# A change to a kernel

A Trainium2 kernel in Tile for eight cores. Each change is traced through the code before it is run; then its result is given, and at the end why.

## The inputs

From the reference program:

~~~python
D_MODEL = 1024
BATCH = 1
SEQ = 256
DEPTH = 1
DEC_BATCH = 1
DEC_SEQ = 1024
PAST_LEN = 128
MIX_WIDTH = D_MODEL
ATTN_WIDTH = MIX_WIDTH // 2
CONV_WIDTH = MIX_WIDTH - ATTN_WIDTH
HEAD_DIM = 64
N_HEADS = ATTN_WIDTH // HEAD_DIM
DILATED_BRANCHES = ((128, 1), (512, 4), (2048, 16))
CONV_KERNEL = 31
D_FF = 2816
FFN_RESIDUAL_WEIGHT = 0.5
IN_PROJ_WIDTH = 3 * ATTN_WIDTH + 2 * CONV_WIDTH
RMS_EPS = 1e-6
LN_EPS = 1e-5
NEG_INF = -1e30
kernel_name = "hymba_longnet_conformer_encoder"
_drawn_inputs = setup_float32
def setup_float32(seed: int = 0) -> dict:
    key = jax.random.key(0)
    ks = jax.random.split(key, 24)
    f32 = jnp.float32
    def nrm(k, shape, scale):
        return jax.random.normal(k, shape, f32) * scale
    def gain(k, n):
        return 1.0 + 0.1 * jax.random.normal(k, (DEPTH, n), f32)
    return {
        "x_prompt": jax.random.normal(ks[0], (BATCH, SEQ, D_MODEL), f32),
        "x_sample": jax.random.normal(ks[1], (DEC_BATCH, DEC_SEQ, D_MODEL), f32),
        "ffn1_pre_g": gain(ks[2], D_MODEL),
        "ffn1_w_gu": nrm(ks[3], (DEPTH, D_MODEL, 2 * D_FF), D_MODEL ** -0.5),
        "ffn1_w_down": nrm(ks[4], (DEPTH, D_FF, D_MODEL), D_FF ** -0.5),
        "ffn1_post_g": gain(ks[5], D_MODEL),
        "mix_pre_g": gain(ks[6], D_MODEL),
        "w_in": nrm(ks[7], (DEPTH, D_MODEL, IN_PROJ_WIDTH), D_MODEL ** -0.5),
        "conv_w": nrm(ks[8], (DEPTH, CONV_KERNEL, 1, CONV_WIDTH), CONV_KERNEL ** -0.5),
        "conv_b": nrm(ks[9], (DEPTH, CONV_WIDTH), 0.02),
        "conv_ln_g": gain(ks[10], CONV_WIDTH),
        "conv_ln_b": nrm(ks[11], (DEPTH, CONV_WIDTH), 0.02),
        "w_out": nrm(ks[12], (DEPTH, MIX_WIDTH, D_MODEL), MIX_WIDTH ** -0.5),
        "mix_post_g": gain(ks[13], D_MODEL),
        "ffn2_pre_g": gain(ks[14], D_MODEL),
        "ffn2_w_gu": nrm(ks[15], (DEPTH, D_MODEL, 2 * D_FF), D_MODEL ** -0.5),
        "ffn2_w_down": nrm(ks[16], (DEPTH, D_FF, D_MODEL), D_FF ** -0.5),
        "ffn2_post_g": gain(ks[17], D_MODEL),
        "final_g": gain(ks[18], D_MODEL),
    }
def setup_float32(seed=0):
    import zlib
    import numpy as np
    out = dict(_drawn_inputs(seed))
    spreads = {}
    factors = {'conv_ln_b': 4.369}
    for name, (base, spread) in spreads.items():
        noise = np.random.default_rng([zlib.crc32(name.encode()), seed]).standard_normal(out[name].shape)
        drawn = base * np.exp(spread * noise) if base else spread * noise
        out[name] = __import__('jax').numpy.asarray(drawn.astype(out[name].dtype))
    for name, factor in factors.items():
        out[name] = (out[name] * factor).astype(out[name].dtype)
    return out
def setup_inputs():
    return {k: jnp.asarray(v).astype(jnp.bfloat16) for k, v in setup_float32(0).items()}
~~~

## The kernel

This version passes the check below. Parts that the changes do not touch are left out, as marked.

~~~python
import numpy as np
import ml_dtypes
import concourse.bass as bass
from concourse import mybir
from concourse.replica_groups import PhysicalAddress, get_dma_mask_from_physical, logical_to_physical_core_id
BF = mybir.dt.bfloat16
F32 = mybir.dt.float32
AF = mybir.ActivationFunctionType
ALU = mybir.AluOpType
AX = mybir.AxisListType
T = 160
TS = 128
TP = 32
NH = 8
GROUP = [list(range(8))]
def input_shard_spec():
    c = ("core_a", "core_b")
    return {"x_prompt": (None, c, None), "x_sample": (None, c, None), "ffn1_w_down": (None, "hbm", None)}
def _tables():
    bf = ml_dtypes.bfloat16
    neg = -1e30
    dtab = np.full((8, 128, 768), neg, np.float32)
# ... lines 23 to 44 left out
    ident = np.eye(128, dtype=np.float32).astype(bf)
# ... lines 46 to 48 left out
    return tab.reshape(8 * 128, 1792), ident, psl
def kernel(tc, ins, outs):
    with tc.manual_schedule(engines={mybir.EngineType.PE, mybir.EngineType.Activation}):
        _body(tc, ins, outs)
def _body(tc, ins, outs):
# ... lines 54 to 58 left out
    vd = nc.dram_tensor("vd", (10 * 128, 512), BF)
    vpd = nc.dram_tensor("vpd", (256, 512), BF)
    with tc.sbuf_pool(name="const", bufs=1) as cp, tc.sbuf_pool(name="wring", bufs=7) as wp, \
            tc.sbuf_pool(name="act", bufs=1) as ap, tc.sbuf_pool(name="work", bufs=2) as kp, \
            tc.psum_pool(name="ps", bufs=6) as ps, tc.psum_pool(name="pst", bufs=2) as pst:
        def ptile(name):
            return ps.tile([128, 512], F32, name="p_" + name, tag="p")
        def stile(name):
            return pst.tile([128, 512], F32, name="s_" + name, tag="s")
        def wtile(name):
            return wp.tile([128, 4096], BF, name=name, tag="w")
        nc.scalar.preload_act_table_set("natural_log_exp_and_others")
        pid_s = nc.sync.partition_id()
        mem = nc.sync.snap(pid_s % 2)
        x_1 = ap.tile([128, 1024], BF, name="x_1", tag="xo")
        x_2 = ap.tile([128, 1024], BF, name="x_2", tag="xq")
        x_3 = ap.tile([64, 1024], BF, name="x_3", tag="xp")
        xs, xpr = ins["x_sample"][0], ins["x_prompt"][0]
        ident = cp.tile([128, 128], BF, name="ident")
        vrow = cp.tile([128, 128], BF, name="vrow")
        crow = cp.tile([128, 128], BF, name="crow")
        psl = cp.tile([128, 2], F32, name="psl")
# ... lines 81 to 90 left out
        off = {}
# ... lines 92 to 110 left out
        def load_gu(wn, j):
            src = ins[wn][0].rearrange("(k p) n -> p k n", p=128)
            w = 512 if j < 5 else 256
            res = []
            for half in range(2):
                tv = wtile(f"{wn}_{j}_{half}")[:, :8 * w].rearrange("p (k n) -> p k n", k=8)
                c0 = half * 2816 + j * 512
                for k in range(0, 8, 4):
                    nc.sync.dma_start(out=tv[:, k:k + 4, :], in_=src[:, k:k + 4, c0:c0 + w])
                res.append(tv)
            return res
        def load_rows(wn, k0, n, ncol, tv=None):
            src = ins[wn][0].rearrange("(k p) n -> p k n", p=128)
            if tv is None:
                tv = wtile(f"{wn}_{k0}")[:, :n * ncol].rearrange("p (k n) -> p k n", k=n)
            for k in range(0, n, 2):
                m = min(2, n - k)
                nc.sync.dma_start(out=tv[:, k:k + m, :], in_=src[:, k0 + k:k0 + k + m, :])
            return [tv[:, k, :] for k in range(n)]
        def load_cols(wn, width, order):
            src = ins[wn][0].rearrange("(k p) n -> p k n", p=128)
            tiles = {}
            for c in order:
                tv = wtile(f"{wn}_{c}")[:, :8 * width].rearrange("p (k n) -> p k n", k=8)
                nc.sync.dma_start(out=tv, in_=src[:, :, c * width:(c + 1) * width])
                tiles[c] = tv
            return tiles
# ... lines 138 to 140 left out
        cdh = [ap.tile([128, 2, 31, 128], BF, name=f"cdiag{i}", tag=f"g16{'ab'[i]}") for i in range(2)]
        cdiag = [cdh[c // 2][:, c % 2] for c in range(4)]
        ones = cp.tile([128, 128], BF, name="ones")
        nc.vector.memset(ones[:], 1.0)
        eps = cp.tile([128, 2], F32, name="eps")
        nc.vector.memset(eps[:, 0:1], 1e-6)
        nc.vector.memset(eps[:, 1:2], 1e-5)
        g1 = cp.tile([128, 8], F32, name="g1")
# ... lines 149 to 151 left out
        hT = ap.tile([128, 8, 2 * T], BF, name="hT", tag="hT")
        xT = ap.tile([128, 8, T], F32, name="xT")
        sq0 = ap.tile([128, 8, 2 * T], BF, name="sq0", tag="ysb")
# ... lines 155 to 163 left out
        def rstd_row(sq_ap, nch, n, scale, e, name, tag="rstd", bufs=2, width=T):
            pp = stile(name)
            for k in range(nch):
                nc.tensor.matmul(pp[:, :n], lhsT=ones[:], rhs=sq_ap[:, k, :], start=(k == 0), stop=(k == nch - 1))
            r = kp.tile([128, width], F32, name="rstd", tag=tag, bufs=bufs)
            nc.scalar.activation(r[:, :n], pp[:, :n], AF.Ln, scale=scale, bias=eps[:, e:e + 1])
            nc.scalar.activation(r[:, :n], r[:, :n], AF.Exp, scale=-0.5)
            return r[:, :n]
        def rstd_col(sq_ap, n, name):
            pp = stile(name)
            for k in range(8):
                nc.tensor.matmul(pp[:n, 0:1], lhsT=sq_ap[:, k, :], rhs=ones[:, 0:1], start=(k == 0), stop=(k == 7))
            r = kp.tile([128, 1], F32, name="rcol", tag="rcol", bufs=3)
            nc.scalar.activation(r[:n], pp[:n, 0:1], AF.Ln, scale=1.0 / 1024, bias=eps[:n, 0:1])
            nc.scalar.activation(r[:n], r[:n], AF.Exp, scale=-0.5)
            return r
        act = ap.tile([128, 11, 2 * T], BF, name="act1", tag="big8")
        def swiglu_act(g, u, r, out, n):
            sg = kp.tile([128, 384], F32, name="sg", tag="sg")
            su = kp.tile([128, 384], F32, name="su", tag="su")
            nc.vector.tensor_tensor(sg[:, :n], g, r, ALU.mult)
            nc.scalar.activation(sg[:, :n], sg[:, :n], AF.Silu)
            nc.vector.tensor_tensor(su[:, :n], u, r, ALU.mult)
            nc.gpsimd.tensor_tensor(out, sg[:, :n], su[:, :n], ALU.mult)
        def gu1_mm(i):
            j, c = divmod(i, 4)
            pp = [ptile("g"), ptile("u")]
            for half in range(2):
                for k in range(8):
                    nc.tensor.matmul(pp[half][:, :2 * T], lhsT=gu1[j, half][:, k, c * 128:(c + 1) * 128], rhs=hT[:, k, :],
                                     start=(k == 0), stop=(k == 7))
            return pp
        def gu1_act(i, pp):
            swiglu_act(pp[0][:, :2 * T], pp[1][:, :2 * T], r0, act[:, i, :], 2 * T)
        pp_0 = gu1_mm(0)
        r0 = rstd_row(sq0, 8, 2 * T, 1.0 / 1024, 0, "r0", tag="r0", bufs=1, width=2 * T)
        gu1_act(0, pp_0)
        gu1_act(1, gu1_mm(1))
        vecs = cp.tile([128, 72], F32, name="vecs")
        cw = cp.tile([128, 124], BF, name="cw")
        pv = stile("vec")
        nc.tensor.transpose(pv[:].bitcast(BF)[:, :nvr], vrow[:nvr, :], ident[:nvr, :nvr])
        nc.vector.tensor_copy(vecs[:, :nvr], pv[:].bitcast(BF)[:, :nvr])
        pv2 = stile("cw")
        nc.tensor.transpose(pv2[:].bitcast(BF)[:, :124], crow[:124, :], ident[:124, :124])
        nc.vector.tensor_copy(cw[:], pv2[:].bitcast(BF)[:, :124])
        for hf in range(2):
            pt = stile("xr")
            pb = pt[:].bitcast(BF)
            for k in range(4):
# ... lines 214 to 216 left out
            nc.scalar.copy(xT[:, hf * 4:hf * 4 + 4, :], pb[:, :4 * T].rearrange("p (k t) -> p k t", k=4))
        def vec(name, c):
            return vecs[:, off[name] + c:off[name] + c + 1]
        hpost = cp.tile([128, 16], F32, name="hpost")
        nc.vector.tensor_scalar(hpost[:, :8], vecs[:, off["ffn1_post_g"]:off["ffn1_post_g"] + 8], 0.5, None, ALU.mult)
        nc.vector.tensor_scalar(hpost[:, 8:], vecs[:, off["ffn2_post_g"]:off["ffn2_post_g"] + 8], 0.5, None, ALU.mult)
        qcl = ap.tile([128, 4, 2, 516], BF, name="qcl", tag="hT")
        qw = ap.tile([128, 4, 2, 128], BF, name="qw")
        qp = ap.tile([128, 4, 2, 128], BF, name="qp")
        kT = ap.tile([128, 10, 4, T], BF, name="kT", tag="gat_a")
        ed = ap.tile([128, 10, 4, 60], BF, name="ed", tag="ed")
        zt = ap.tile([128, 512], BF, name="zt", tag="vs")
        idsl = cp.tile([128, NH, 128], BF, name="idsl")
        idp = cp.tile([128, 2, 128], BF, name="idp")
# ... lines 231 to 242 left out
        btab = cp.tile([128, 1792], BF, name="btab")
        nc.sync.dma_start(out=btab[:], in_=tab_d[bass.ds(pid_s * 128, 128), :])
        win = load_cols("w_in", 512, [4, 3, 1, 2, 0])
        for i in range(2, 11):
            gu1_act(i, gu1_mm(i))
            if i < 10:
                c, hf = divmod(i - 2, 2)
                t0, t1 = (0, 16) if hf == 0 else (16, 31)
                (nc.vector, nc.gpsimd)[hf].tensor_tensor(cdiag[c][:, t0:t1, :], ident[:].unsqueeze(1).to_broadcast([128, t1 - t0, 128]),
                                                         cw[:, t0 * 4 + c:t1 * 4:4].unsqueeze(2).to_broadcast([128, t1 - t0, 128]), ALU.mult)
        wout = load_rows("w_out", 0, 4, 1024) + load_rows("w_out", 4, 4, 1024)
        nc.scalar.preload_act_table_set("natural_log_exp_and_others")
        y_sb = ap.tile([128, 8, T], F32, name="y_sb", tag="ysb")
        def bc(r, m, n):
            return r.unsqueeze(1).to_broadcast([128, m, n])
        def both(out, a, b, op, split=5):
            nc.vector.tensor_tensor(out[:, :split, :], a[:, :split, :], b[:, :split, :], op)
            nc.gpsimd.tensor_tensor(out[:, split:, :], a[:, split:, :], b[:, split:, :], op)
        def gvec(name, n):
            return vecs[:, off[name]:off[name] + 8].unsqueeze(2).to_broadcast([128, 8, n])
        class Norm:
            def __init__(self, c0, n, gpost, gpre, hout, add=None):
                self.c0, self.n, self.gpre, self.hout, self.add = c0, n, gpre, hout, add
                self.cs = slice(c0, c0 + n)
                self.gp = gpost.unsqueeze(2).to_broadcast([128, 8, n])
                self.sq = kp.tile([128, 8, 128], BF, name="sqb", tag="sqb")[:, :, :n]
                self.yv = y_sb[:, :, self.cs]
            def evac(self, bank, o0, no):
                bv = bank[:, :no * self.n].rearrange("p (o t) -> p o t", o=no)
                os = slice(o0, o0 + no)
                if self.add is None:
                    nc.scalar.activation(self.sq[:, os, :], bv, AF.Square)
                    nc.vector.tensor_tensor(self.yv[:, os, :], bv, self.gp[:, os, :], ALU.mult)
                else:
                    nc.vector.tensor_tensor(self.yv[:, os, :], bv, self.add[:, os, :], ALU.add)
                    nc.scalar.activation(self.sq[:, os, :], self.yv[:, os, :], AF.Square)
                    nc.gpsimd.tensor_tensor(self.yv[:, os, :], self.yv[:, os, :], self.gp[:, os, :], ALU.mult)
            def st1(self):
                n, yv, xv = self.n, self.yv, xT[:, :, self.cs]
                r = bc(rstd_row(self.sq, 8, n, 1.0 / 1024, 0, "post"), 8, n)
                both(yv, yv, r, ALU.mult)
                both(xv, xv, yv, ALU.add)
                both(self.hout[:, :, self.cs], xv, gvec(self.gpre, n), ALU.mult)
                nc.scalar.activation(self.sq, xv, AF.Square)
            def row(self):
                self.r = rstd_row(self.sq, 8, self.n, 1.0 / 1024, 0, "pre", tag="rpre")
                return self.r
            def col(self):
                self.rc = rstd_col(self.sq, self.n, "prec")
                return self.rc
        def down(wk, srck, c0, n, o0, no, bank=None, ks=None, first=True, last=True):
            bank = bank or ptile("dn")
            ks = ks or range(len(wk))
            for o in range(no):
                for i, k in enumerate(ks):
                    nc.tensor.matmul(bank[:, o * n:(o + 1) * n], lhsT=wk[k][:, (o0 + o) * 128:(o0 + o + 1) * 128], rhs=srck(k)[:, c0:c0 + n],
                                     start=(first and i == 0 and (last or o == 0)), stop=(last and i == len(ks) - 1 and (first or o == no - 1)))
            return bank
        ysend_t = ap.tile([128, 8 * T], BF, name="ysend", tag="sqbuf")
        yr_t = ap.tile([128, 8 * T], BF, name="yr", tag="yr")
        def yblk(t, blk):
            return t[:, 8 * blk[0]:8 * (blk[0] + blk[1])].rearrange("p (o t) -> p o t", o=8)
        h2 = ap.tile([128, 8, T], BF, name="h2", tag="h")
        k_own = ap.tile([128, 4, T], BF, name="k_own")
        q_sb = ap.tile([128, 4, T], BF, name="q_sb")
        v_s = ap.tile([128, 512], BF, name="v_s", tag="vs")
        v_p = ap.tile([32, 512], BF, name="v_p")
        e_own = ap.tile([128, 4, 60], BF, name="e_own")
        glu_s = ap.tile([128, 4, 128], BF, name="glu_s")
        glu_b = ap.tile([128, 4, 5, 62], BF, name="glu_b")
        actk = lambda k: act[:, k, :]
        BA, BB = (0, 96), (96, 64)
        def peer(blk, b):
            c0, n = blk
            bank = down(dn1, actk, T + c0, n, 4 * b, 4)
            bv = bank[:, :4 * n].rearrange("p (o t) -> p o t", o=4)
            nc.scalar.copy(yblk(ysend_t, blk)[:, 4 * b:4 * b + 4, :], bv)
        def send(cc, si, blk):
            c0, n = blk
            for arm in tc.SwitchCoreId([mybir.EngineType.Pool], n=128):
                dst = logical_to_physical_core_id(arm.logical ^ 1)
                pa = PhysicalAddress.from_phys(dst)
                cc.remote_dma(yr_t[:, 8 * c0:8 * (c0 + n)], ysend_t[:, 8 * c0:8 * (c0 + n)], remote_sem=cc.sems[si], pid=pa.pnc, routing_id=pa.rid,
                              dma_engine_mask=get_dma_mask_from_physical(int(arm), dst))
            cc.wait_inc(cc.sems[si], 16, acquire=[yr_t[:, 8 * c0:8 * (c0 + n)]])
        def proj(wt, dst, blk):
            c0, n = blk
            for c in range(4):
                for k in range(8):
                    nc.tensor.matmul(dst[:, c * n:(c + 1) * n], lhsT=wt[:, k, c * 128:(c + 1) * 128], rhs=h2[:, k, c0:c0 + n],
                                     start=(k == 0), stop=(k == 7))
        def c4(t, n):
            return t[:, :4 * n].rearrange("p (c t) -> p c t", c=4)
        def sigmoid_tail(e):
            nc.vector.tensor_scalar(e, e, 1e37, 1.0, ALU.min, ALU.add)
            nc.scalar.activation(e, e, AF.Ln)
            nc.scalar.activation(e, e, AF.Exp, scale=-1.0)
        def gate_b(blk, r):
            n = blk[1]
            pb = ptile("gb")
            proj(win[4], pb, blk)
            eg = kp.tile([128, 384], F32, name="eg", tag="sg")
            nc.vector.tensor_tensor(c4(eg, n), c4(pb, n), bc(r, 4, n), ALU.mult)
            nc.scalar.activation(eg[:, :4 * n], eg[:, :4 * n], AF.Exp, scale=-1.0)
            sigmoid_tail(eg[:, :4 * n])
            return eg
        def gate_a(blk, r, eg, segs):
            n = blk[1]
            pa = ptile("ga")
            proj(win[3], pa, blk)
            ta = kp.tile([128, 384], F32, name="ta", tag="su")
            nc.vector.tensor_tensor(c4(ta, n), c4(pa, n), bc(r, 4, n), ALU.mult)
            for dst, a, b in segs:
                nc.vector.tensor_tensor(dst, c4(eg, n)[:, :, a:b], c4(ta, n)[:, :, a:b], ALU.mult)
        def keys(blk, r):
            c0, n = blk
            pk = ptile("k")
            proj(win[1], pk, blk)
            nc.vector.tensor_tensor(k_own[:, :, c0:c0 + n], c4(pk, n), bc(r, 4, n), ALU.mult)
        def queries(blk, r):
            c0, n = blk
            pq = ptile("q")
            proj(win[0], pq, blk)
            nc.vector.scalar_tensor_tensor(q_sb[:, :, c0:c0 + n], c4(pq, n), 0.125, bc(r, 4, n), ALU.mult, ALU.mult)
        def values(blk):
            c0, n = blk
            pv = ptile("v")
            for k in range(8):
                nc.tensor.matmul(pv[:n, :], lhsT=h2[:, k, c0:c0 + n], rhs=win[2][:, k, :], start=(k == 0), stop=(k == 7))
            return pv
        with tc.collective(replica_groups=GROUP, alternate_barrier_sems=True, shared_outs=[yr_t[:]], sems=2) as cc:
# ... lines 374 to 376 left out
            nA = Norm(*BA, hpost[:, 0:8], "mix_pre_g", h2, add=yblk(yr_t, BA))
            oa0 = down(dn1, actk, *BA, 0, 4)
            oa1 = down(dn1, actk, *BA, 4, 4)
            peer(BB, 0)
            nA.evac(oa0, 0, 4)
            nA.evac(oa1, 4, 4)
            peer(BB, 1)
            send(cc, 1, BB)
        nA.st1()
        nB = Norm(*BB, hpost[:, 0:8], "mix_pre_g", h2, add=yblk(yr_t, BB))
        ob0 = down(dn1, actk, *BB, 0, 4)
        ob1 = down(dn1, actk, *BB, 4, 4)
        rA = nA.row()
        cA = nA.col()
        nB.evac(ob0, 0, 4)
        nB.evac(ob1, 4, 4)
        egA = gate_b(BA, rA)
        nB.st1()
        gate_a(BA, rA, egA, [(glu_s[:, :, 0:96], 0, 96)])
        keys(BA, rA)
        rB = nB.row()
        cB = nB.col()
        pvA = values(BA)
        nc.scalar.activation(v_s[0:96, :], pvA[0:96, :], AF.Copy, scale=cA[0:96])
        nc.gpsimd.tensor_copy(e_own[:, :, 0:15], glu_s[:, :, 0:15])
        nc.gpsimd.tensor_copy(glu_b[:, :, 0, 15:62], glu_s[:, :, 0:47])
        nc.gpsimd.tensor_copy(glu_b[:, :, 1, :], glu_s[:, :, 17:79])
        egB = gate_b(BB, rB)
        gate_a(BB, rB, egB, [(glu_s[:, :, 96:128], 0, 32), (glu_b[:, :, 4, 15:47], 32, 64)])
        nc.vector.tensor_copy(e_own[:, :, 15:30], glu_s[:, :, 113:128])
        nc.vector.tensor_copy(e_own[:, :, 30:45], glu_b[:, :, 4, 15:30])
        nc.vector.tensor_copy(e_own[:, :, 45:60], glu_b[:, :, 4, 32:47])
        keys(BB, rB)
        pvB = values(BB)
        nc.scalar.activation(v_s[96:128, :], pvB[0:32, :], AF.Copy, scale=cB[0:32])
        nc.scalar.activation(v_p[:], pvB[32:64, :], AF.Copy, scale=cB[32:64])
        nc.vector.tensor_copy(glu_b[:, :, 2, :], glu_s[:, :, 49:111])
        nc.vector.tensor_copy(glu_b[:, :, 3, 0:47], glu_s[:, :, 81:128])
        vdm = vd[128:9 * 128, :]
        with tc.collective(replica_groups=GROUP, shared_outs=[kT[:, 1:9], vdm, vpd[:, :], ed[:, 1:9]], sems=4) as cc:
# ... lines 417 to 421 left out
            i3 = cc.remote_dma_broadcast_einops(vpd[:, :], v_p[:], remote_sem=cc.sems[2], repeat="R p f -> S (R p) f")
            cc.wait_inc(cc.sems[3], i4, acquire=[ed[:, 1:9]])
            cc.wait_inc(cc.sems[0], i1, acquire=[kT[:, 1:9]])
            cc.wait_inc(cc.sems[1], i2, acquire=[vdm])
            cc.wait_inc(cc.sems[2], i3, acquire=[vpd[:, :]])
        queries(BA, rA)
        queries(BB, rB)
        for c in range(4):
            for hf in range(2):
                rs = slice(64 * hf, 64 * hf + 64)
                nc.gpsimd.tensor_copy(qcl[rs, c, hf, :].rearrange("p (c k) -> p c k", k=129)[:, :, 0:128:4],
                                      q_sb[rs, c, :TS].rearrange("p (n c) -> p c n", c=4))
                nc.vector.tensor_copy(qw[rs, c, hf, :], q_sb[rs, c, :TS])
                hh = 2 * c + hf
                nc.vector.tensor_copy(qp[rs, c, hf, 32 * (hh % 4):32 * (hh % 4) + 32], q_sb[rs, c, TS:])
# ... lines 437 to 443 left out
        nc.vector.tensor_copy(glu_b[:, :, 4, 0:15], ed[:, bass.ds(pid_v, 1), :, 45:60].squeeze(1))
        nc.vector.tensor_copy(glu_b[:, :, 4, 47:62], ed[:, bass.ds(pid_v + 2, 1), :, 30:45].squeeze(1))
        kwin = ap.tile([128, 4, 128], BF, name="kwin")
        nc.vector.tensor_copy(kwin[:, :, 0:64], kT[:, bass.ds(pid_v + 2, 1), :, 0:64].squeeze(1))
        nc.vector.tensor_copy(kwin[:, :, 64:128], kT[:, bass.ds(pid_v, 1), :, 64:128].squeeze(1))
        vwin = ap.tile([128, 512], BF, name="vwin")
        vcl = ap.tile([128, 2, 4, 512], BF, name="vcl", tag="big8")
        vpt = ap.tile([128, 2, 512], BF, name="vpt", tag="xp")
# ... lines 452 to 455 left out
        oT = ap.tile([128, 4, T], BF, name="oT")
        c_sb = ap.tile([128, 4, T], F32, name="c_sb", tag="ed")
        c_bf = ap.tile([128, 4, T], BF, name="c_bf", tag="yr")
        def softmax(S, n):
            nm = kp.tile([128, 1], F32, name="nm", tag="nm", bufs=4)
            den = kp.tile([128, 1], F32, name="den", tag="den", bufs=4)
            nc.vector.tensor_reduce(nm[:], S[:, :n], AX.X, ALU.max, negate=True)
            P = kp.tile([128, 512], BF, name="P", tag="P", bufs=4)
            nc.scalar.activation(P[:, :n], S[:, :n], AF.Exp, bias=nm[:], accum_out=den[:])
            nc.vector.reciprocal(den[:], den[:])
            dg = kp.tile([128, 128], BF, name="dg", tag="dg", bufs=4)
            nc.vector.tensor_scalar(dg[:], ident[:], den[:], None, ALU.mult)
            return P, dg, n
        def transp(Pn):
            P, dg, n = Pn
            pt = ptile("pt")
            for b in range(n // 128):
                nc.tensor.matmul(pt[:, b * 128:(b + 1) * 128], lhsT=P[:, b * 128:(b + 1) * 128], rhs=dg[:], start=True, stop=True)
            PT = kp.tile([128, 512], BF, name="PT", tag="PT", bufs=7)
            nc.scalar.copy(PT[:, :n // 2], pt[:, :n // 2])
            nc.vector.tensor_copy(PT[:, n // 2:n], pt[:, n // 2:n])
            return PT
        def s_head(h):
            ch, hf = divmod(h, 2)
            S = ptile("S")
            nc.tensor.matmul(S[:], lhsT=idsl[:, h, :], rhs=btab[:, 0:512], start=True, stop=False)
            nc.tensor.matmul(S[:, 256:512], lhsT=ident[:], rhs=btab[:, 768:1024], start=False, stop=False)
            nc.tensor.matmul(S[:, 256:512], lhsT=ident[:], rhs=btab[:, 1280:1536], start=False, stop=False)
            nc.tensor.matmul(S[:, 0:128], lhsT=qw[:, ch, hf, :], rhs=k_own[:, ch, :TS], start=False, stop=False)
            nc.tensor.matmul(S[:, 128:256], lhsT=qw[:, ch, hf, :], rhs=kwin[:, ch, :], start=False, stop=False)
            for c in range(4):
                nc.tensor.matmul(S[:, 256:512].rearrange("p (r n) -> p r n", n=32), lhsT=qcl[:, ch, hf, c * 128:(c + 1) * 128],
                                 rhs=kT[:, 1:9, ch, c:128:4], start=False, stop=(c == 3))
            return softmax(S, 512)
        def s_prompt(t):
            S = ptile("Sp")
            nc.tensor.matmul(S[:, :256], lhsT=idp[:, t, :], rhs=btab[:, 512:768], start=True, stop=False)
            nc.tensor.matmul(S[:, :256], lhsT=ident[:], rhs=btab[:, 1024:1280], start=False, stop=False)
            nc.tensor.matmul(S[:, :256], lhsT=ident[:], rhs=btab[:, 1536:1792], start=False, stop=False)
            for g in range(4):
                h = 4 * t + g
                nc.tensor.matmul(S[:, :256].rearrange("p (r n) -> p r n", n=32), lhsT=qp[:, h // 2, h % 2, :],
                                 rhs=kT[:, 1:9, h // 2, TS:], start=False, stop=(g == 3))
            return softmax(S, 256)
        def pv_head(h, PT):
            ch, hf = divmod(h, 2)
            cs = slice(ch * 128, ch * 128 + 128)
            O = stile("O")
            nc.tensor.matmul(O[:, :TS], lhsT=v_s[:, cs], rhs=PT[:, 0:128], start=True, stop=False)
            nc.tensor.matmul(O[:, :TS], lhsT=vwin[:, cs], rhs=PT[:, 128:256], start=False, stop=False)
            for b in range(2):
                for c in range(4):
                    nc.tensor.matmul(O[:, c:TS:4], lhsT=vcl[:, b, c, cs], rhs=PT[:, 256 + 128 * b + c:384 + 128 * b:4],
                                     start=False, stop=(b == 1 and c == 3))
            rs = slice(64 * hf, 64 * hf + 64)
            nc.vector.tensor_copy(oT[rs, ch, :TS], O[rs, :TS])
        def pv_prompt(t, PT):
            O = stile("Op")
            for g in range(4):
                h = 4 * t + g
                for b in range(2):
                    nc.tensor.matmul(O[:, g * 32:(g + 1) * 32], lhsT=vpt[:, b, (h // 2) * 128:(h // 2 + 1) * 128],
                                     rhs=PT[:, b * 128 + g * 32:b * 128 + (g + 1) * 32], start=(b == 0), stop=(b == 1))
            for hf in range(2):
                rs = slice(64 * hf, 64 * hf + 64)
                nc.vector.tensor_copy(oT[rs, 2 * t:2 * t + 2, TS:], O[rs, :128].rearrange("p (a b i) -> p a b i", b=2, i=32)[:, :, hf, :])
        def conv(c):
            pc = ptile("cv")
            for t in range(31):
                nc.tensor.matmul(pc[:, :T].rearrange("p (b n) -> p b n", n=32), lhsT=cdiag[c][:, t, :], rhs=glu_b[:, c, :, t:t + 32],
                                 start=(t == 0), stop=(t == 30))
            nc.scalar.activation(c_sb[:, c, :], pc[:, :T], AF.Identity, bias=vec("conv_b", c))
            nc.vector.tensor_scalar(c_bf[:, c, :], pc[:, :T], vec("conv_b", c), None, ALU.add)
        def ln_mean():
            pm = stile("mu")
            for k in range(4):
                nc.tensor.matmul(pm[:, :T], lhsT=ones[:], rhs=c_bf[:, k, :], start=(k == 0), stop=(k == 3))
            mu = kp.tile([128, T], F32, name="mu", tag="rstd")
            nc.scalar.mul(mu[:], pm[:, :T], 1.0 / 512)
            nc.vector.tensor_tensor(c_sb[:], c_sb[:], bc(mu[:], 4, T), ALU.subtract)
            nc.scalar.activation(c_bf[:], c_sb[:], AF.Square)
        cT = ap.tile([128, 4, T], BF, name="cT")
        def ln_var():
            r = rstd_row(c_bf, 4, T, 1.0 / 512, 1, "ln")
            nc.vector.tensor_tensor(c_sb[:], c_sb[:], bc(r, 4, T), ALU.mult)
            for c in range(4):
                nc.gpsimd.tensor_scalar(c_sb[:, c, :], c_sb[:, c, :], vec("conv_ln_g", c), vec("conv_ln_b", c), ALU.mult, ALU.add)
            ce = ap.tile([128, 4, T], F32, name="ce", tag="sqbuf")
            nc.scalar.activation(ce[:], c_sb[:], AF.Exp, scale=-1.0)
            sigmoid_tail(ce[:])
            nc.vector.tensor_tensor(cT[:], c_sb[:], ce[:], ALU.mult)
        P, PT = {}, {}
        def do(seq):
            for item in seq.split():
                kind, i = item[0], int(item[1:])
                if kind == "c":
                    conv(i)
                elif kind == "s":
                    P[i] = s_head(i) if i < 8 else s_prompt(i - 8)
                elif kind == "t":
                    PT[i] = transp(P[i])
                elif kind == "v":
                    pv_head(i, PT[i]) if i < 8 else pv_prompt(i - 8, PT[i])
                elif kind == "m":
                    ln_mean()
                else:
                    ln_var()
        msrc = lambda k: oT[:, k, :] if k < 4 else cT[:, k - 4, :]
        gm = vecs[:, off["mix_post_g"]:off["mix_post_g"] + 8]
        h3 = ap.tile([128, 8, T], BF, name="h3", tag="h")
        SA, SB = (0, 128), (128, 32)
        do("c0 c1 s0 c2 s1 s2 c3 s3 t0 m0 s4 t1 s5 t2 r0 s6 t3 s7 t4 v0 t5 v1 t6 v2 t7")
        dh = [ap.tile([128, 8, 1024], BF, name=f"dn2_{i}", tag=f"g16{'ab'[i]}") for i in range(2)]
        dn2 = load_rows("ffn2_w_down", 0, 8, 1024, dh[0]) + load_rows("ffn2_w_down", 8, 8, 1024, dh[1])
# ... lines 570 to 575 left out
        do("v3 s8 v4 v5 s9 v6 v7")
        nA = Norm(*SA, gm, "ffn2_pre_g", h3)
# ... lines 578 to 581 left out
        do("t8 t9")
        nA.st1()
        do("v8 v9")
        nB = Norm(*SB, gm, "ffn2_pre_g", h3)
        wb = down(wout, msrc, *SB, 0, 8)
        nB.evac(wb, 0, 8)
        rA = nA.row()
        nB.st1()
        act2 = ap.tile([128, 22, T], BF, name="act2", tag="big8")
        r2 = kp.tile([128, T], F32, name="r2", tag="r2", bufs=1)
        def gu2_mm(i, c0, n):
            j, c = divmod(i, 4)
            pp = ptile("gu")
            for half in range(2):
                for k in range(8):
                    nc.tensor.matmul(pp[:, half * n:(half + 1) * n], lhsT=gu2[j, half][:, k, c * 128:(c + 1) * 128],
                                     rhs=h3[:, k, c0:c0 + n], start=(k == 0), stop=(k == 7))
            return pp
        def gu2_act(i, c0, n, pp):
            swiglu_act(pp[:, :n], pp[:, n:2 * n], r2[:, c0:c0 + n], act2[:, i, c0:c0 + n], n)
        nc.vector.tensor_copy(r2[:, :128], rA)
        pA = [gu2_mm(i, *SA) for i in range(3)]
        rB = nB.row()
        nc.vector.tensor_copy(r2[:, 128:], rB)
# ... lines 606 to 612 left out
        oF = ap.tile([128, 8, T], BF, name="oF", tag="h")
        all_a = ap.tile([96, 8, 1024], BF, name="all_a", tag="gat_a")
        all_b = ap.tile([64, 8, 1024], BF, name="all_b", tag="hT")
        o_a = ap.tile([96, 1024], BF, name="o_a", tag="xo")
        o_b = ap.tile([64, 1024], BF, name="o_b", tag="xq")
        act2k = lambda k: act2[:, k, :]
        g2p = hpost[:, 8:16]
        def emit(blk, dst, rc):
            c0, n = blk
            pt = stile("ot")
            pb = pt[:].bitcast(BF)
            for k in range(8):
                nc.tensor.transpose(pb[:n, k * 128:(k + 1) * 128], oF[:, k, c0:c0 + n], ident[:])
            nc.scalar.activation(dst[:, :512], pb[:n, :512], AF.Copy, scale=rc[:n])
            nc.vector.tensor_scalar(dst[:, 512:], pb[:n, 512:], rc[:n], None, ALU.mult)
        nA = Norm(*BA, g2p, "final_g", oF)
        for b in range(2):
            nA.evac(down(dn2, act2k, *BA, 4 * b, 4), 4 * b, 4)
        nB = Norm(*BB, g2p, "final_g", oF)
        b0 = down(dn2, act2k, *BB, 0, 4)
        nA.st1()
        nB.evac(b0, 0, 4)
        b1 = down(dn2, act2k, *BB, 4, 4)
        nB.evac(b1, 4, 4)
        emit(BA, o_a, nA.col())
        nB.st1()
        emit(BB, o_b, nB.col())
        with tc.collective(replica_groups=GROUP, shared_outs=[all_a[:], all_b[:]], sems=2) as cc:
            for i, (dst, src) in enumerate(((all_a, o_a), (all_b, o_b))):
                inc = cc.remote_dma_broadcast_einops(dst[:], src[:], remote_sem=cc.sems[i], repeat="R p f -> S p R f")
                cc.wait_inc(cc.sems[i], inc, acquire=[dst[:]])
        osv = outs[1][0].rearrange("(r p) f -> p r f", p=128)
        nc.sync.dma_start(out=osv[0:96], in_=all_a[:])
        nc.sync.dma_start(out=osv[96:128], in_=all_b[0:32])
        nc.scalar.dma_start(out=outs[0][0].rearrange("(r p) f -> p r f", p=32), in_=all_b[32:64])
~~~

## The check

Each version is built for the chip and then run in the instruction-level simulator with its race detector on. The run must end, and the outputs must be finite and agree with the reference within bounds. A version can fail by a data race, a semaphore race, a deadlock, NaN or inf, wrong values, a read of memory that it has not written, or a refusal by the build. The simulator fills memory that was never written with NaN and refuses most reads of bytes that still belong to an earlier tile. Tile gives a tile its slot at its first write; tiles of one tag take their slots in the order in which the code first writes them, while other ready work may be reordered; a deadlock over slots is found when the kernel is built.

## Change 1, to the kernel above

~~~diff
--- before.py
+++ after.py
@@ -75,8 +75,8 @@
         x_3 = ap.tile([64, 1024], BF, name="x_3", tag="xp")
         xs, xpr = ins["x_sample"][0], ins["x_prompt"][0]
         ident = cp.tile([128, 128], BF, name="ident")
-        vrow = cp.tile([128, 128], BF, name="vrow")
-        crow = cp.tile([128, 128], BF, name="crow")
+        vrow = ap.tile([128, 128], BF, name="vrow", tag="vwin")
+        crow = ap.tile([128, 128], BF, name="crow", tag="kwin")
         psl = cp.tile([128, 2], F32, name="psl")
         nc.sync.dma_start(out=x_1[:], in_=xs[bass.ds(mem * 128, 128), :])
         nc.sync.dma_start(out=x_2[32:128, :], in_=xs[bass.ds(128 - mem * 128, 96), :])
@@ -184,7 +184,7 @@
             nc.vector.tensor_tensor(sg[:, :n], g, r, ALU.mult)
             nc.scalar.activation(sg[:, :n], sg[:, :n], AF.Silu)
             nc.vector.tensor_tensor(su[:, :n], u, r, ALU.mult)
-            nc.gpsimd.tensor_tensor(out, sg[:, :n], su[:, :n], ALU.mult)
+            nc.vector.tensor_tensor(out, sg[:, :n], su[:, :n], ALU.mult)
         def gu1_mm(i):
             j, c = divmod(i, 4)
             pp = [ptile("g"), ptile("u")]
@@ -201,12 +201,14 @@
         gu1_act(1, gu1_mm(1))
         vecs = cp.tile([128, 72], F32, name="vecs")
         cw = cp.tile([128, 124], BF, name="cw")
+        cwf = cp.tile([128, 124], F32, name="cwf")
         pv = stile("vec")
         nc.tensor.transpose(pv[:].bitcast(BF)[:, :nvr], vrow[:nvr, :], ident[:nvr, :nvr])
         nc.vector.tensor_copy(vecs[:, :nvr], pv[:].bitcast(BF)[:, :nvr])
         pv2 = stile("cw")
         nc.tensor.transpose(pv2[:].bitcast(BF)[:, :124], crow[:124, :], ident[:124, :124])
         nc.vector.tensor_copy(cw[:], pv2[:].bitcast(BF)[:, :124])
+        nc.vector.tensor_copy(cwf[:], cw[:])
         for hf in range(2):
             pt = stile("xr")
             pb = pt[:].bitcast(BF)
@@ -247,9 +249,11 @@
             gu1_act(i, gu1_mm(i))
             if i < 10:
                 c, hf = divmod(i - 2, 2)
-                t0, t1 = (0, 16) if hf == 0 else (16, 31)
-                (nc.vector, nc.gpsimd)[hf].tensor_tensor(cdiag[c][:, t0:t1, :], ident[:].unsqueeze(1).to_broadcast([128, t1 - t0, 128]),
-                                                         cw[:, t0 * 4 + c:t1 * 4:4].unsqueeze(2).to_broadcast([128, t1 - t0, 128]), ALU.mult)
+                if hf == 0:
+                    nc.gpsimd.tensor_tensor(cdiag[c][:, 0:14, :], ident[:].unsqueeze(1).to_broadcast([128, 14, 128]),
+                                            cw[:, c:56:4].unsqueeze(2).to_broadcast([128, 14, 128]), ALU.mult)
+                for t in range(14 + 9 * hf, 23 + 8 * hf):
+                    nc.scalar.activation(cdiag[c][:, t, :], ident[:], AF.Copy, scale=cwf[:, t * 4 + c:t * 4 + c + 1])
         wout = load_rows("w_out", 0, 4, 1024) + load_rows("w_out", 4, 4, 1024)
         nc.scalar.preload_act_table_set("natural_log_exp_and_others")
         y_sb = ap.tile([128, 8, T], F32, name="y_sb", tag="ysb")
@@ -290,12 +294,12 @@
             def col(self):
                 self.rc = rstd_col(self.sq, self.n, "prec")
                 return self.rc
-        def down(wk, srck, c0, n, o0, no, bank=None, ks=None, first=True, last=True):
+        def down(wk, srck, c0, n, o0, no, bank=None, ks=None, first=True, last=True, at=0):
             bank = bank or ptile("dn")
             ks = ks or range(len(wk))
             for o in range(no):
                 for i, k in enumerate(ks):
-                    nc.tensor.matmul(bank[:, o * n:(o + 1) * n], lhsT=wk[k][:, (o0 + o) * 128:(o0 + o + 1) * 128], rhs=srck(k)[:, c0:c0 + n],
+                    nc.tensor.matmul(bank[:, (at + o) * n:(at + o + 1) * n], lhsT=wk[k][:, (o0 + o) * 128:(o0 + o + 1) * 128], rhs=srck(k)[:, c0:c0 + n],
                                      start=(first and i == 0 and (last or o == 0)), stop=(last and i == len(ks) - 1 and (first or o == no - 1)))
             return bank
         ysend_t = ap.tile([128, 8 * T], BF, name="ysend", tag="sqbuf")
@@ -341,6 +345,7 @@
             n = blk[1]
             pb = ptile("gb")
             proj(win[4], pb, blk)
+            r = r() if callable(r) else r
             eg = kp.tile([128, 384], F32, name="eg", tag="sg")
             nc.vector.tensor_tensor(c4(eg, n), c4(pb, n), bc(r, 4, n), ALU.mult)
             nc.scalar.activation(eg[:, :4 * n], eg[:, :4 * n], AF.Exp, scale=-1.0)
@@ -376,40 +381,39 @@
             send(cc, 0, BA)
             nA = Norm(*BA, hpost[:, 0:8], "mix_pre_g", h2, add=yblk(yr_t, BA))
             oa0 = down(dn1, actk, *BA, 0, 4)
+            nA.evac(oa0, 0, 4)
             oa1 = down(dn1, actk, *BA, 4, 4)
+            nA.evac(oa1, 4, 4)
             peer(BB, 0)
-            nA.evac(oa0, 0, 4)
-            nA.evac(oa1, 4, 4)
             peer(BB, 1)
             send(cc, 1, BB)
         nA.st1()
         nB = Norm(*BB, hpost[:, 0:8], "mix_pre_g", h2, add=yblk(yr_t, BB))
         ob0 = down(dn1, actk, *BB, 0, 4)
+        nB.evac(ob0, 0, 4)
         ob1 = down(dn1, actk, *BB, 4, 4)
         rA = nA.row()
-        cA = nA.col()
-        nB.evac(ob0, 0, 4)
         nB.evac(ob1, 4, 4)
         egA = gate_b(BA, rA)
         nB.st1()
         gate_a(BA, rA, egA, [(glu_s[:, :, 0:96], 0, 96)])
         keys(BA, rA)
-        rB = nB.row()
+        egB = gate_b(BB, lambda: nB.row())
+        gate_a(BB, nB.r, egB, [(glu_s[:, :, 96:128], 0, 32), (glu_b[:, :, 4, 15:47], 32, 64)])
+        nc.vector.tensor_copy(e_own[:, :, 0:15], glu_s[:, :, 0:15])
+        nc.vector.tensor_copy(e_own[:, :, 15:30], glu_s[:, :, 113:128])
+        nc.vector.tensor_copy(e_own[:, :, 30:45], glu_b[:, :, 4, 15:30])
+        nc.vector.tensor_copy(e_own[:, :, 45:60], glu_b[:, :, 4, 32:47])
+        keys(BB, nB.r)
+        cA = nA.col()
         cB = nB.col()
         pvA = values(BA)
         nc.scalar.activation(v_s[0:96, :], pvA[0:96, :], AF.Copy, scale=cA[0:96])
-        nc.gpsimd.tensor_copy(e_own[:, :, 0:15], glu_s[:, :, 0:15])
-        nc.gpsimd.tensor_copy(glu_b[:, :, 0, 15:62], glu_s[:, :, 0:47])
-        nc.gpsimd.tensor_copy(glu_b[:, :, 1, :], glu_s[:, :, 17:79])
-        egB = gate_b(BB, rB)
-        gate_a(BB, rB, egB, [(glu_s[:, :, 96:128], 0, 32), (glu_b[:, :, 4, 15:47], 32, 64)])
-        nc.vector.tensor_copy(e_own[:, :, 15:30], glu_s[:, :, 113:128])
-        nc.vector.tensor_copy(e_own[:, :, 30:45], glu_b[:, :, 4, 15:30])
-        nc.vector.tensor_copy(e_own[:, :, 45:60], glu_b[:, :, 4, 32:47])
-        keys(BB, rB)
         pvB = values(BB)
         nc.scalar.activation(v_s[96:128, :], pvB[0:32, :], AF.Copy, scale=cB[0:32])
         nc.scalar.activation(v_p[:], pvB[32:64, :], AF.Copy, scale=cB[32:64])
+        nc.vector.tensor_copy(glu_b[:, :, 0, 15:62], glu_s[:, :, 0:47])
+        nc.vector.tensor_copy(glu_b[:, :, 1, :], glu_s[:, :, 17:79])
         nc.vector.tensor_copy(glu_b[:, :, 2, :], glu_s[:, :, 49:111])
         nc.vector.tensor_copy(glu_b[:, :, 3, 0:47], glu_s[:, :, 81:128])
         vdm = vd[128:9 * 128, :]
@@ -425,15 +429,16 @@
             cc.wait_inc(cc.sems[1], i2, acquire=[vdm])
             cc.wait_inc(cc.sems[2], i3, acquire=[vpd[:, :]])
         queries(BA, rA)
-        queries(BB, rB)
-        for c in range(4):
-            for hf in range(2):
-                rs = slice(64 * hf, 64 * hf + 64)
-                nc.gpsimd.tensor_copy(qcl[rs, c, hf, :].rearrange("p (c k) -> p c k", k=129)[:, :, 0:128:4],
-                                      q_sb[rs, c, :TS].rearrange("p (n c) -> p c n", c=4))
-                nc.vector.tensor_copy(qw[rs, c, hf, :], q_sb[rs, c, :TS])
-                hh = 2 * c + hf
-                nc.vector.tensor_copy(qp[rs, c, hf, 32 * (hh % 4):32 * (hh % 4) + 32], q_sb[rs, c, TS:])
+        queries(BB, nB.r)
+        for hf in range(2):
+            rs = slice(64 * hf, 64 * hf + 64)
+            nc.vector.tensor_copy(qw[rs, :, hf, :], q_sb[rs, :, :TS])
+            for c in range(4):
+                nc.scalar.copy(qcl[rs, c, hf, :].rearrange("p (c k) -> p c k", k=129)[:, :, 0:128:4],
+                               q_sb[rs, c, :TS].rearrange("p (n c) -> p c n", c=4))
+            for c2 in range(2):
+                o = 64 * c2 + 32 * hf
+                nc.vector.tensor_copy(qp[rs, c2::2, hf, o:o + 32], q_sb[rs, c2::2, TS:])
         gu2 = {}
         for j in range(3):
             gu2[j, 0], gu2[j, 1] = load_gu("ffn2_w_gu", j)
@@ -443,10 +448,10 @@
         nc.vector.tensor_copy(glu_b[:, :, 3, 47:62], ed[:, bass.ds(pid_v + 2, 1), :, 0:15].squeeze(1))
         nc.vector.tensor_copy(glu_b[:, :, 4, 0:15], ed[:, bass.ds(pid_v, 1), :, 45:60].squeeze(1))
         nc.vector.tensor_copy(glu_b[:, :, 4, 47:62], ed[:, bass.ds(pid_v + 2, 1), :, 30:45].squeeze(1))
-        kwin = ap.tile([128, 4, 128], BF, name="kwin")
+        kwin = ap.tile([128, 4, 128], BF, name="kwin", tag="kwin")
         nc.vector.tensor_copy(kwin[:, :, 0:64], kT[:, bass.ds(pid_v + 2, 1), :, 0:64].squeeze(1))
         nc.vector.tensor_copy(kwin[:, :, 64:128], kT[:, bass.ds(pid_v, 1), :, 64:128].squeeze(1))
-        vwin = ap.tile([128, 512], BF, name="vwin")
+        vwin = ap.tile([128, 512], BF, name="vwin", tag="vwin")
         vcl = ap.tile([128, 2, 4, 512], BF, name="vcl", tag="big8")
         vpt = ap.tile([128, 2, 512], BF, name="vpt", tag="xp")
         nc.gpsimd.dma_start(out=vcl[:], in_=vdm.rearrange("(b n c) d -> n b c d", b=2, c=4))
@@ -466,14 +471,16 @@
             dg = kp.tile([128, 128], BF, name="dg", tag="dg", bufs=4)
             nc.vector.tensor_scalar(dg[:], ident[:], den[:], None, ALU.mult)
             return P, dg, n
-        def transp(Pn):
+        def transp(Pn, h):
             P, dg, n = Pn
             pt = ptile("pt")
             for b in range(n // 128):
                 nc.tensor.matmul(pt[:, b * 128:(b + 1) * 128], lhsT=P[:, b * 128:(b + 1) * 128], rhs=dg[:], start=True, stop=True)
             PT = kp.tile([128, 512], BF, name="PT", tag="PT", bufs=7)
-            nc.scalar.copy(PT[:, :n // 2], pt[:, :n // 2])
-            nc.vector.tensor_copy(PT[:, n // 2:n], pt[:, n // 2:n])
+            if n == 512 and h % 8 in (1, 4, 6):
+                nc.vector.tensor_copy(PT[:, :n], pt[:, :n])
+            else:
+                nc.scalar.copy(PT[:, :n], pt[:, :n])
             return PT
         def s_head(h):
             ch, hf = divmod(h, 2)
@@ -525,7 +532,7 @@
                 nc.tensor.matmul(pc[:, :T].rearrange("p (b n) -> p b n", n=32), lhsT=cdiag[c][:, t, :], rhs=glu_b[:, c, :, t:t + 32],
                                  start=(t == 0), stop=(t == 30))
             nc.scalar.activation(c_sb[:, c, :], pc[:, :T], AF.Identity, bias=vec("conv_b", c))
-            nc.vector.tensor_scalar(c_bf[:, c, :], pc[:, :T], vec("conv_b", c), None, ALU.add)
+            nc.gpsimd.tensor_copy(c_bf[:, c, :], c_sb[:, c, :])
         def ln_mean():
             pm = stile("mu")
             for k in range(4):
@@ -535,13 +542,18 @@
             nc.vector.tensor_tensor(c_sb[:], c_sb[:], bc(mu[:], 4, T), ALU.subtract)
             nc.scalar.activation(c_bf[:], c_sb[:], AF.Square)
         cT = ap.tile([128, 4, T], BF, name="cT")
+        ngb = cp.tile([128, 8], F32, name="ngb")
+        for i, nm in enumerate(("conv_ln_g", "conv_ln_b")):
+            nc.gpsimd.tensor_scalar(ngb[:, 4 * i:4 * i + 4], vecs[:, off[nm]:off[nm] + 4], -1.0, 1.0, ALU.mult, ALU.mult)
+        ce = ap.tile([128, 4, T], F32, name="ce", tag="sqbuf")
         def ln_var():
             r = rstd_row(c_bf, 4, T, 1.0 / 512, 1, "ln")
             nc.vector.tensor_tensor(c_sb[:], c_sb[:], bc(r, 4, T), ALU.mult)
+        def ln_exp():
             for c in range(4):
+                nc.scalar.activation(ce[:, c, :], c_sb[:, c, :], AF.Exp, scale=ngb[:, c:c + 1], bias=ngb[:, 4 + c:5 + c])
                 nc.gpsimd.tensor_scalar(c_sb[:, c, :], c_sb[:, c, :], vec("conv_ln_g", c), vec("conv_ln_b", c), ALU.mult, ALU.add)
-            ce = ap.tile([128, 4, T], F32, name="ce", tag="sqbuf")
-            nc.scalar.activation(ce[:], c_sb[:], AF.Exp, scale=-1.0)
+        def ln_silu():
             sigmoid_tail(ce[:])
             nc.vector.tensor_tensor(cT[:], c_sb[:], ce[:], ALU.mult)
         P, PT = {}, {}
@@ -553,18 +565,22 @@
                 elif kind == "s":
                     P[i] = s_head(i) if i < 8 else s_prompt(i - 8)
                 elif kind == "t":
-                    PT[i] = transp(P[i])
+                    PT[i] = transp(P[i], i)
                 elif kind == "v":
                     pv_head(i, PT[i]) if i < 8 else pv_prompt(i - 8, PT[i])
                 elif kind == "m":
                     ln_mean()
+                elif kind == "r":
+                    ln_var()
+                elif kind == "g":
+                    ln_exp()
                 else:
-                    ln_var()
+                    ln_silu()
         msrc = lambda k: oT[:, k, :] if k < 4 else cT[:, k - 4, :]
         gm = vecs[:, off["mix_post_g"]:off["mix_post_g"] + 8]
         h3 = ap.tile([128, 8, T], BF, name="h3", tag="h")
         SA, SB = (0, 128), (128, 32)
-        do("c0 c1 s0 c2 s1 s2 c3 s3 t0 m0 s4 t1 s5 t2 r0 s6 t3 s7 t4 v0 t5 v1 t6 v2 t7")
+        do("c0 c1 c2 s0 c3 s1 m0 s2 t0 s3 r0 t1 s4 t2 g0 s5 v0 t3 s6 v1 t4 h0 s7 v2 t5 s8 v3 t6 s9 v4 t7")
         dh = [ap.tile([128, 8, 1024], BF, name=f"dn2_{i}", tag=f"g16{'ab'[i]}") for i in range(2)]
         dn2 = load_rows("ffn2_w_down", 0, 8, 1024, dh[0]) + load_rows("ffn2_w_down", 8, 8, 1024, dh[1])
         for j in range(3, 6):
@@ -573,20 +589,17 @@
         conv_ks, attn_ks = range(4, 8), range(4)
         wa0 = down(wout, msrc, *SA, 0, 4, ks=conv_ks, last=False)
         wa1 = down(wout, msrc, *SA, 4, 4, ks=conv_ks, last=False)
-        do("v3 s8 v4 v5 s9 v6 v7")
+        do("v5 t8 v6 t9 v7")
         nA = Norm(*SA, gm, "ffn2_pre_g", h3)
         down(wout, msrc, *SA, 0, 4, bank=wa0, ks=attn_ks, first=False)
         nA.evac(wa0, 0, 4)
         down(wout, msrc, *SA, 4, 4, bank=wa1, ks=attn_ks, first=False)
         nA.evac(wa1, 4, 4)
-        do("t8 t9")
-        nA.st1()
         do("v8 v9")
         nB = Norm(*SB, gm, "ffn2_pre_g", h3)
+        nA.st1()
         wb = down(wout, msrc, *SB, 0, 8)
         nB.evac(wb, 0, 8)
-        rA = nA.row()
-        nB.st1()
         act2 = ap.tile([128, 22, T], BF, name="act2", tag="big8")
         r2 = kp.tile([128, T], F32, name="r2", tag="r2", bufs=1)
         def gu2_mm(i, c0, n):
@@ -599,10 +612,11 @@
             return pp
         def gu2_act(i, c0, n, pp):
             swiglu_act(pp[:, :n], pp[:, n:2 * n], r2[:, c0:c0 + n], act2[:, i, c0:c0 + n], n)
-        nc.vector.tensor_copy(r2[:, :128], rA)
-        pA = [gu2_mm(i, *SA) for i in range(3)]
-        rB = nB.row()
-        nc.vector.tensor_copy(r2[:, 128:], rB)
+        pA = [gu2_mm(i, *SA) for i in range(2)]
+        nc.vector.tensor_copy(r2[:, :128], nA.row())
+        nB.st1()
+        pA.append(gu2_mm(2, *SA))
+        nc.vector.tensor_copy(r2[:, 128:], nB.row())
         for i in range(3):
             gu2_act(i, *SA, pA[i])
         for i in range(3):
@@ -619,29 +633,43 @@
         g2p = hpost[:, 8:16]
         def emit(blk, dst, rc):
             c0, n = blk
-            pt = stile("ot")
-            pb = pt[:].bitcast(BF)
-            for k in range(8):
-                nc.tensor.transpose(pb[:n, k * 128:(k + 1) * 128], oF[:, k, c0:c0 + n], ident[:])
-            nc.scalar.activation(dst[:, :512], pb[:n, :512], AF.Copy, scale=rc[:n])
-            nc.vector.tensor_scalar(dst[:, 512:], pb[:n, 512:], rc[:n], None, ALU.mult)
-        nA = Norm(*BA, g2p, "final_g", oF)
-        for b in range(2):
-            nA.evac(down(dn2, act2k, *BA, 4 * b, 4), 4 * b, 4)
-        nB = Norm(*BB, g2p, "final_g", oF)
-        b0 = down(dn2, act2k, *BB, 0, 4)
-        nA.st1()
-        nB.evac(b0, 0, 4)
-        b1 = down(dn2, act2k, *BB, 4, 4)
-        nB.evac(b1, 4, 4)
-        emit(BA, o_a, nA.col())
-        nB.st1()
-        emit(BB, o_b, nB.col())
-        with tc.collective(replica_groups=GROUP, shared_outs=[all_a[:], all_b[:]], sems=2) as cc:
-            for i, (dst, src) in enumerate(((all_a, o_a), (all_b, o_b))):
-                inc = cc.remote_dma_broadcast_einops(dst[:], src[:], remote_sem=cc.sems[i], repeat="R p f -> S p R f")
-                cc.wait_inc(cc.sems[i], inc, acquire=[dst[:]])
+            for half in range(2):
+                pt = stile("ot")
+                pb = pt[:].bitcast(BF)
+                for k in range(4):
+                    nc.tensor.transpose(pb[:n, k * 128:(k + 1) * 128], oF[:, 4 * half + k, c0:c0 + n], ident[:])
+                if half == 0:
+                    nc.scalar.activation(dst[:, :512], pb[:n, :512], AF.Copy, scale=rc[:n])
+                else:
+                    nc.vector.tensor_scalar(dst[:, 512:], pb[:n, :512], rc[:n], None, ALU.mult)
+        def send0(cc, si, dst, src):
+            for arm in tc.SwitchCoreId([mybir.EngineType.Pool], n=128):
+                rank = arm.logical % 8
+                root = logical_to_physical_core_id(arm.logical - rank)
+                pa = PhysicalAddress.from_phys(root)
+                cc.remote_dma(dst[:, rank, :], src[:], remote_sem=cc.sems[si], pid=pa.pnc, routing_id=pa.rid,
+                              dma_engine_mask=get_dma_mask_from_physical(int(arm), root))
+                if rank == 0:
+                    total = sum(bin(get_dma_mask_from_physical(logical_to_physical_core_id(arm.logical + r), root)).count("1") for r in range(8))
+                    cc.wait_inc(cc.sems[si], total, acquire=[dst[:]])
+        with tc.collective(replica_groups=GROUP, alternate_barrier_sems=True, shared_outs=[all_a[:], all_b[:]], sems=2) as cc:
+            nA = Norm(*BA, g2p, "final_g", oF)
+            for b in range(2):
+                nA.evac(down(dn2, act2k, *BA, 4 * b, 4), 4 * b, 4)
+            nB = Norm(*BB, g2p, "final_g", oF)
+            b0 = down(dn2, act2k, *BB, 0, 2)
+            nA.st1()
+            down(dn2, act2k, *BB, 2, 2, bank=b0, at=2)
+            nB.evac(b0, 0, 4)
+            b1 = down(dn2, act2k, *BB, 4, 4)
+            nB.evac(b1, 4, 4)
+            emit(BA, o_a, nA.col())
+            send0(cc, 0, all_a, o_a)
+            nB.st1()
+            emit(BB, o_b, nB.col())
+            send0(cc, 1, all_b, o_b)
         osv = outs[1][0].rearrange("(r p) f -> p r f", p=128)
-        nc.sync.dma_start(out=osv[0:96], in_=all_a[:])
-        nc.sync.dma_start(out=osv[96:128], in_=all_b[0:32])
-        nc.scalar.dma_start(out=outs[0][0].rearrange("(r p) f -> p r f", p=32), in_=all_b[32:64])
+        with tc.If(pid_s == 0):
+            nc.sync.dma_start(out=osv[0:96], in_=all_a[:])
+            nc.sync.dma_start(out=osv[96:128], in_=all_b[0:32])
+            nc.sync.dma_start(out=outs[0][0].rearrange("(r p) f -> p r f", p=32), in_=all_b[32:64])
~~~

### Trace

1. Hunks in the diff's order.
- `vrow` and `crow` move to pool `act`, tags `vwin` and `kwin`.
- `swiglu_act`'s last product moves from GpSimd to VectorE.
- New F32 tile `cwf`; `cdiag` is now built by GpSimd for t 0–13 and by ScalarE for the rest.
- `down` gains `at`; `gate_b` accepts a callable `r`.
- Evacuations come earlier in the first collective; `row`, `col`, `e_own` and `glu_b` steps are reordered.
- `qw`, `qcl` and `qp` are filled by other instructions; `kwin` and `vwin` get explicit tags.
- `transp` evacuates on one engine; `c_bf` is copied from `c_sb`; new tile `ngb`; the convolution tail splits into `r`, `g`, `h`.
- New `do` sequences; norm, row and `gu2_mm` are reordered.
- `emit` uses two banks; `send0` gathers to rank 0; stores sit under `tc.If(pid_s == 0)`.

2. Tags `vwin` and `kwin`: could the window tiles wait for ever on the rows? The only printed readers of `vrow` and `crow` are the two transposes, written long before `kwin`'s first copies. The loads that fill them are left out, but the names are unchanged. `vwin` needs 1024 bytes and `vrow` 256, so the larger tile sets the slot. Pool `const` loses 512 bytes and gains 496 + 32, so a space sum is not needed.

3. `cdiag`: are all 31 taps written once? With hf = 0, GpSimd writes 0:14 and ScalarE `range(14, 23)`; with hf = 1, `range(23, 31)`. 14 + 9 + 8 = 31, without overlap. `cw[:, c:56:4]` has 14 columns for each c from 0 to 3. The last scale column is 30 * 4 + 3 = 123, inside 124. `cwf` is written from `cw` before i = 2, and GpSimd touches only SBUF. Closed by the ranges.

4. First collective: `nA.evac(oa0, 0, 4)` now precedes `peer(BB, 0)`. Its ScalarE `Square` needs `yr_t`'s BA columns, so ScalarE stalls until the partner's BA data lands, before copying BB into `ysend_t`. Could both cores stall on each other? The partner's `send(cc, 0, BA)` needs its own BA copies, written earlier. BB's send depends on BA's arrival, and BA's send on nothing later, so there is no cycle.

5. `gate_b(BB, lambda: nB.row())`: `proj` runs first, then `row` sets `nB.r`; the next line, `gate_a(BB, nB.r, ...)`, reads it. `nB.st1()` already wrote `nB.sq`. Tag `sqb` has two slots, and both late `col()` calls come before any third Norm. `rpre` has two slots, for `rA` and `nB.r`, read last by `queries`; the next `rpre` write is in the FFN2 part.

6. `e_own` is complete before the exchange: 0:15, 15:30, 30:45 and 45:60 all precede it. The moved `glu_b` blocks 0 and 1 keep the ranges 15:62 and 0:62 and come before `conv`.

7. `qp`: before, the offset was 32 * (hh % 4) with hh = 2c + hf. For c = 3, hf = 1: 7 % 4 = 3, offset 96. Now c2 = 1 gives 64 + 32 = 96 for c in {1, 3}. For c = 0, hf = 0 both give 0. Shapes are [64, 2, 32] on both sides. `qw` copies [64, 4, 128] whole. `qcl`'s pattern is unchanged; only its engine differs.

8. Sequence. P has four slots: after s3 the live ones are P1, P2, P3; s4 follows t1, s9 follows t6. At most three wait. PT has seven: t0, t1, t2, then each v frees one. Every t follows its s, every v its t; `h0` precedes `wa0`, which reads `cT`. The first string ends at v4 and t7, and the second covers v5, t8, v6, t9, v7. `wa0` and `wa1` hold two of six `p` banks, leaving four for t8 and t9. PE and ScalarE keep written order, and each step needs only earlier ones.

9. `transp`: with n = 256 (t8, t9) the test `n == 512` fails and ScalarE copies 256 columns, all that `pv_prompt` reads. For heads either branch writes 512.

10. Convolution tail: `c_bf` is rounded from the same sum as before, read from SBUF, which GpSimd may reach. `ngb` holds −g in 0:4 and −b in 4:8. Exp gives exp(−(g·x + b)) from the normalised `c_sb`, before GpSimd overwrites that chunk with g·x + b; Tile orders this write after the read. The Trainium skill's ScalarE page states func(scale * in + bias) with per-partition pointers for both. `sigmoid_tail` clamps at 1e37. `ce` takes tag `sqbuf` long after `ysend_t`'s send.

11. FFN2: `gu2_mm` on SA reads `h3` after `nA.st1()`; `gu2_mm(2, *SA)` also reads SA. `r2` 0:128 and 128:160 are both written before `gu2_act`.

12. `down(..., BB, 2, 2, bank=b0, at=2)` writes columns 128:256 after 0:128 closed. Does its start flag harm the first half? The PSUM page of the Trainium skill says a first matmul clears bits and not data, and the first half's groups are complete. `nA.st1()` between uses an `s` bank. Closed.

13. `emit`: each half transposes four blocks of 128 bf16, 1024 bytes, into its own `s` bank; ScalarE and VectorE read different banks. VectorE and ScalarE reads of bf16 from PSUM are legal.

14. `send0`: rank r writes `dst[:, rank, :]`, [96, 1024] or [64, 1024], into the root's tile, disjoint by rank. The root waits for the sum of mask bits over eight senders; two semaphores keep A and B apart. Do counts agree with `send`'s 16? They do if each masked engine posts one and a pair's mask has 16 bits; the Trainium skill does not give the mask helper. Rank 0 sends to itself; the earlier broadcast with `R` also filled the own slot. The root's GpSimd waits on A before its share of `nB.st1()`, but no peer's A send depends on the root's B. Earlier tenants of `gat_a` and `hT`, `kT` and `qcl`, have their last readers before the collective opens.

15. Stores: only core 0 stores, after `acquire=[dst[:]]` in the rank-0 arm; other cores skip, so their partial gather tiles are never read. All three stores are on sync, whose value `pid_s` is. Whether the other cores' outputs are compared is not shown.

16. Weighing: no printed line gives a cycle, overlap or unwritten read. The riskiest new access is the root's read of `all_a` and `all_b`, closed by `cc.wait_inc(cc.sems[si], total, acquire=[dst[:]])`. What stays open is the mask count and who reads the other cores' outputs. The forecast is a pass.

Verdict before the run: it passes the check (chance of passing: 71 in 100).

### Result

The version passed the check.

## Why change 1 passed

A near version read memory that it had not written, or went out of bounds:

~~~text
concourse.bass_interp.WorkerFailure: Worker process crashed during simulation: 6 (exit code 1), 7 (exit code 1)
Worker 6 raised RuntimeError: Attempt to read data for sbuf tensor all_a_3122 (id: 235) accessed memory that's potentially conflicting with
- kT_324 (line 228, id: 43)
(The other workers' errors are in this exception's `raised`, and on stderr.)
~~~

From that version to this one:

~~~diff
--- before.py
+++ after.py
@@ -670,5 +670,6 @@
             send0(cc, 1, all_b, o_b)
         osv = outs[1][0].rearrange("(r p) f -> p r f", p=128)
-        nc.sync.dma_start(out=osv[0:96], in_=all_a[:])
-        nc.sync.dma_start(out=osv[96:128], in_=all_b[0:32])
-        nc.scalar.dma_start(out=outs[0][0].rearrange("(r p) f -> p r f", p=32), in_=all_b[32:64])
+        with tc.If(pid_s == 0):
+            nc.sync.dma_start(out=osv[0:96], in_=all_a[:])
+            nc.sync.dma_start(out=osv[96:128], in_=all_b[0:32])
+            nc.sync.dma_start(out=outs[0][0].rearrange("(r p) f -> p r f", p=32), in_=all_b[32:64])
~~~

The riskiest place is the end. In `send0` every core writes `dst[:, rank, :]` into the tile of `root`, and only the arm with `rank == 0` announces a count. So on cores 1 to 7 nothing ever writes `all_a` or `all_b`. The line that keeps this right is `with tc.If(pid_s == 0):`, since only the core that receives the rows then reads them.

The near version lacks that line: all eight cores run `nc.sync.dma_start(out=osv[0:96], in_=all_a[:])`. Its message names worker 6, reading `all_a` where the bytes may conflict with `kT`. Both tiles carry `tag="gat_a"`, so on a core without a delivery the slot still holds `kT`. Worker 7 crashed too, but its message is not printed.

The deciding rule is the stated check: most reads of bytes that still belong to an earlier tile are refused, and the near version's read of `all_a` was one of them. The collective does not help there. Here `cc.wait_inc` only declares a count, and at the join of the arms the other cores' totals are padded up, so their reads may proceed with no data. On core 0, `acquire=[dst[:]]` makes the stores wait for the whole count.

On a chip. No chip run of this version is shown, and a pass in the simulator leaves that open.

The trace in hindsight. Step 15 decided it: only core 0 stores, so the other tiles are not read.

Two steps hold false words. Step 14: "The root's GpSimd waits on A before its share of `nB.st1()`"; `cc.wait_inc` executes nothing there and holds no engine; later users of `all_a` wait. Step 15: "their partial gather tiles"; those tiles get no rows at all, since all eight sends go to the root.

In step 2, "so a space sum is not needed" does not follow from its own numbers: 496 + 32 is 528, and with `cwf`'s 496 bytes padded to 512 it is 544, so pool `const` grows by 32 bytes, and only the build shows that it still fits.

Step 4 rested on left-out lines for the BA copies, and step 14 on the unprinted mask helper. The pass settles, for this simulator run, that the announced total is met and that the other cores need not store their outputs.

To carry over. When a broadcast becomes a gather to one core, check that every later read of the gathered tile is confined to the core that receives it; a count declared in one arm does not fill the tile on the others.
